# A change to a kernel

A Trainium2 kernel in raw Bass. Each change is traced through the code before it is run; then its result is given, and at the end why.

## The inputs

From the reference program:

~~~python
D_MODEL = 1024
BATCH = 1
SEQ = 512
DEPTH = 2
GRID_W = 64
Q_BLOCK = 128
N_BRANCHES = 4
BRANCH_WIDTH = 256
A_Q_HEADS = 4
A_KV_HEADS = 2
A_HEAD_DIM = 64
ROPE_THETA = 10000.0
SSM_HEADS = 4
SSM_HEAD_DIM = 64
SSM_GROUPS = 2
SSM_STATE = 128
SSM_CONV = 5
SSM_CHUNK = 128
DIFF_HEADS = 4
DIFF_QK_DIM = 32
DIFF_V_DIM = 64
REL_BUCKETS = 32
REL_MAX_DIST = 128
SGU_GROUPS = 4
SGU_GROUP_DIM = 64
SGU_CHUNK = 128
N_EXPERTS = 16
EC_CAPACITY = 2
D_FF_EXPERT = 1024
PLE_DIM = 256
EPS = 1e-6
IN_SIZES = (
    A_Q_HEADS * A_HEAD_DIM, A_KV_HEADS * A_HEAD_DIM, A_KV_HEADS * A_HEAD_DIM,
    SSM_HEADS * SSM_HEAD_DIM, SSM_HEADS * SSM_HEAD_DIM,
    SSM_GROUPS * SSM_STATE, SSM_GROUPS * SSM_STATE, SSM_HEADS, SSM_HEADS,
    DIFF_HEADS * 2 * DIFF_QK_DIM, DIFF_HEADS * 2 * DIFF_QK_DIM, DIFF_HEADS * DIFF_V_DIM,
    2 * SGU_GROUPS * SGU_GROUP_DIM,
)
IN_WIDTH = sum(IN_SIZES)
CONV_CH = SSM_HEADS * SSM_HEAD_DIM + 2 * SSM_GROUPS * SSM_STATE
N_MIXERS = 2
def setup_inputs(seed=0):
    out = dict(first_inputs(seed))
    for name, value in second_inputs(seed + 1).items():
        if name != "x":
            out[name + "_2"] = value
    return out
def setup_inputs(seed=0):
    import zlib
    import numpy as np
    out = dict(_drawn_inputs(seed))
    spreads = {}
    factors = {'g_qnorm': 6.839, 'g_knorm': 6.635, 'd_skip': 2.954, 'g_ple': 3.607, 'ffn_conv_b_2': 2.77}
    for name, (base, spread) in spreads.items():
        noise = np.random.default_rng([zlib.crc32(name.encode()), seed]).standard_normal(out[name].shape)
        drawn = base * np.exp(spread * noise) if base else spread * noise
        out[name] = __import__('jax').numpy.asarray(drawn.astype(out[name].dtype))
    for name, factor in factors.items():
        out[name] = (out[name] * factor).astype(out[name].dtype)
    return out
~~~

## The kernel

This version passes the check below. Parts that the changes do not touch are left out, as marked.

~~~python
import math
from contextlib import ExitStack, contextmanager
import concourse.bass as bass
import numpy as np
from concourse import mybir
F32 = mybir.dt.float32
F32R = mybir.dt.float32r
ALU = mybir.AluOpType
ACT = mybir.ActivationFunctionType
AXX = mybir.AxisListType.X
P = 128
S = 512
D = 1024
TB = S // P
# ... lines 15 to 41 left out
    def inc(self):
        self.made += 1
        return self.sem, 1
# ... lines 45 to 47 left out
    def ge(self, n):
        return self.sem, self.base + n
    def own(self):
        return self.sem, self.made
class Order:
    def __init__(self, eng, done):
        self.eng, self.done = eng, done
    def __call__(self, ins):
        ins.then_inc(*self.done.inc())
        self.eng.wait_ge(self.done.sem, self.done.made)
class Signals:
# ... lines 59 to 68 left out
    def part(self):
# ... lines 70 to 85 left out
    def __init__(self, steps, n, act=None, dve=None):
        self.steps, self.n, self.act, self.dve, self.needs, self.step_needs = steps, n, act, dve, None, {}
class Ring:
    def __init__(self, v, ctx, size, raw_slots, at=None):
        nc, sig = v.nc, v.sig
# ... lines 91 to 113 left out
        for at, src in srcs:
# ... lines 115 to 117 left out
    def high(self, act, n):
# ... lines 119 to 125 left out
        act.activation(self.w_hi[n % 2][:, 0:e], self.raw[n % self.RAW][:, 0:e], ACT.Copy).then_inc(*self.hi_made.inc())
    def rest(self, dve, n):
# ... lines 128 to 132 left out
        dve.tensor_tensor(self.w_lo[n % 2][:, 0:e], self.raw[n % self.RAW][:, 0:e], self.w_hi[n % 2][:, 0:e].bitcast(F32),
                          ALU.subtract).then_inc(*self.lo_made.inc())
class Dense:
    def __init__(self, v, ctx, tiles, raw_slots=3, banks=None, at=None, ring=None, first_banks=()):
        self.v, self.tiles = v, tiles
        sig = v.sig
# ... lines 139 to 150 left out
        self.bank, self.before, last_in = [], [], {}
# ... lines 152 to 176 left out
    def run(self, pool=None, after_load=None, side=None, lead=None, tail=None, following=()):
        v, tiles, first, flat, ring, n0 = self.v, self.tiles, self.first, self.flat, self.ring, self.n0
        act_n, dve_n, count = self.act_n, self.dve_n, len(self.tiles)
        nc, sig = v.nc, v.sig
# ... lines 181 to 309 left out
        def first_tile_by_rows(pe, n):
# ... lines 311 to 322 left out
            for kt in range(KT):
                pe.wait_ge(*lead.lo_done.ge(kt + 1))
                for out, steps in groups:
                    st, mv, of_w = steps[kt]
                    ins = pe.matmul(out, st[not of_w], mv[of_w], start=False, stop=(kt == KT - 1))
                    if kt == KT - 1:
                        last.append(ins)
            for i, ins in enumerate(last):
                ins.then_inc(*summed.inc())
# ... lines 332 to 376 left out
        for k, bank in enumerate(self.bank):
            v.bank_taken[id(bank)] = [act_took.ge(act_n[k]), dve_took.ge(dve_n[k])]
        sig.stage_end()
class Norm:
    tile, raw, behind, low_weights_second = 0, False, 0, False
    def __init__(self, v, turn, gains, sq, dense=None, groups=None):
        def sig(name):
            return v.sig(f"{name}{turn}")
        self.v, self.gains, self.sq, self.bank = v, gains, sq, v.ps[7]
# ... lines 386 to 438 left out
    def low(self, dve):
        v = self.v
        for kt in range(KT):
            dve.wait_ge(*self.hi_done.ge(kt + 1))
            dve.tensor_tensor(v.h_lo[:, kt, :], v.h_plain[:, kt, :], v.h_hi[:, kt, :].bitcast(F32), ALU.subtract).then_inc(*self.lo_done.inc())
# ... lines 444 to 467 left out
    def act_main(self, act):
        v = self.v
        for kt in range(KT):
            act.wait_ge(*self.scaled.ge(kt + 1))
            act.activation(v.h_hi[:, kt, :], v.h_plain[:, kt, :], ACT.Copy).then_inc(*self.hi_done.inc())
# ... lines 473 to 475 left out
class RawNorm(Norm):
    raw = True
    def __init__(self, v, turn, gains, sq, dense, groups, at, rows_at, low_at=None):
# ... lines 479 to 491 left out
    def raw_high(self, act, kt):
        act.wait_ge(*self.added(kt))
        act.activation(self.raw_hi[:, kt, :], self.v.x[:, kt, :], ACT.Copy, scale=self.gains[:, kt:kt + 1]).then_inc(*self.raw_high_done.inc())
    def raw_rest(self, dve, kt):
        dve.wait_ge(*self.raw_high_to(kt + 1))
        dve.scalar_tensor_tensor(out=self.raw_lo[:, kt, :], in0=self.v.x[:, kt, :], scalar=self.gains[:, kt:kt + 1], in1=self.raw_hi[:, kt, :].bitcast(F32),
                                 op0=ALU.mult, op1=ALU.subtract).then_inc(*self.raw_rest_done.inc())
# ... lines 499 to 537 left out
    def act_main(self, act):
        act.wait_ge(*self.rows.ge(1))
        act.activation(self.rows_kept[:], self.bank[:], ACT.Copy).then_inc(*self.rows_copied.inc())
# ... lines 541 to 557 left out
class RouterNorm(Norm):
# ... lines 559 to 561 left out
    def gain_router(self, dve):
        v = self.v
        dve.tensor_tensor(v.w_router[:], v.w_router[:], self.gains.unsqueeze(2).to_broadcast([P, KT, 16]), ALU.mult).then_inc(*self.gained.inc())
# ... lines 565 to 589 left out
class StartNorm(Norm):
# ... lines 591 to 610 left out
    def act_main(self, act):
        v = self.v
        super().act_main(act)
        for i in range(2):
            act.activation(v.rel_wide[:, i * S:(i + 1) * S], v.ps[3 + i][:], ACT.Copy).then_inc(*v.sig("rel_copied").inc())
class DoubleNorm(Norm):
# ... lines 617 to 619 left out
    def part(self, pe, kt):
# ... lines 621 to 652 left out
    def pe_before_tile(self, pe):
        self.part(pe, KT - 1).then_inc(*self.summed.inc())
# ... lines 655 to 663 left out
class RawDoubleNorm(RawNorm, DoubleNorm):
# ... lines 665 to 683 left out
    def sums(self, pe):
        self.part(pe, KT - 2)
        self.part(pe, KT - 1).then_inc(*self.summed.inc())
# ... lines 687 to 691 left out
    nc, sig = v.nc, v.sig
# ... lines 693 to 722 left out
def copy_to(dst):
    return lambda act, ps: act.activation(dst, ps[:, 0:dst.shape[-1]], ACT.Copy)
# ... lines 725 to 737 left out
class SmallValues:
    def __init__(self, v, layer):
        self.v, self.layer = v, slice(layer, layer + 1)
# ... lines 741 to 750 left out
    def act(self, act):
        v, c, prods, exps = self.v, self.v.col, self.prods, self.exps
        act.wait_ge(*prods.ge(2))
        act.activation(v.small[:, 2:3], v.small[:, 0:1], ACT.Exp).then_inc(*exps.inc())
        act.activation(v.small[:, 3:4], v.small[:, 1:2], ACT.Exp).then_inc(*exps.inc())
        act.activation(v.expa[:], c("a_log"), ACT.Exp).then_inc(*exps.inc())
# ... lines 757 to 767 left out
        at = COLS["conv_w"][0]
        dve.tensor_scalar(v.conv_half[:], v.cols[:, at:at + 36], 0.5, None, ALU.mult)
    def dve_lambda(self, dve):
# ... lines 771 to 773 left out
        order(dve.tensor_tensor(v.small[:, 4:5], v.small[:, 3:4], v.small[:, 2:3], ALU.subtract))
        order(dve.tensor_tensor(v.neg_lam, v.small[:, 4:5], c("lam_init")[:, 0:1], ALU.subtract))
def start_stage(v, norm, x_loaded):
    nc, sig = v.nc, v.sig
    W, K = REL_W, 1024
    v.rel_scratch = nc.dram_tensor("rel_scratch", [4, P * W], F32, kind="Internal").ap()
    def place(name, shape, at):
        return nc.alloc_sbuf_tensor_at(name, shape, F32, offset=v.layer_base + at)
    v.rel_wide, onehot, table = place("rel_wide", [P, W], 84 * K), place("bucket_onehot", [32, W], 64 * K), place("rel_table", [32, P], 68 * K)
# ... lines 783 to 826 left out
class MixerWork:
# ... lines 828 to 832 left out
    def __init__(self, v):
        nc, sig = v.nc, v.sig
        K = 1024
        def place(name, shape, at, dt=F32):
            return nc.alloc_sbuf_tensor_at(v.name(name), shape, dt, offset=v.layer_base + at)
        self.v, self.sig = v, sig
        self.br_hi, self.br_lo = place("branch_hi", [P, 8, S], 0, F32R), place("branch_lo", [P, 8, S], 16 * K, F32R)
# ... lines 840 to 844 left out
        self.xbc, self.z = place("xbc", [P, 6, S + 4], xbc_at), place("z", [P, 2, S], z_at)
        self.acc = place("merged", [P, KT, S], acc_at)
        self.gate = [place(f"gate{i}", [P, S], gate_at + 2 * K * i) for i in range(3)]
        self.m_hi, self.m_lo = place("merged_hi", [P, KT, S], e_at, F32R), place("merged_lo", [P, KT, S], e_at + 16 * K, F32R)
        self.uv = place("uv", [P, 4, S], xbc_at)
        self.ws, self.bs = place("w_spatial_t", [P, 4, P], xbc_at + 8 * K), place("b_spatial", [P, 2, P], xbc_at + 10 * K)
        self.v_tok = place("v_tok", [P, TB, 256], z_at)
        self.rel = place("rel_bias", [P, 4, 896], acc_at)
        self.dval, self.dq = place("dval", [P, TB, 256], acc_at + 14 * K), place("dq", [P, 2, S], acc_at + 18 * K)
        self.dk, self.o_c = place("dk", [P, 2, S], 0), place("o_c", [P, 2, S], 16 * K)
        self.conv_acc = [place(f"conv_acc{i}", [P, S], 2 * K * i) for i in range(2)]
        self.q, self.kd, self.kf, self.val = (place("q", [P, 2, S], e_at), place("k_twice", [P, 2, S], e_at + 4 * K), place("k", [P, S], e_at + 8 * K),
                                              place("val", [P, TB, P], e_at + 10 * K))
        places = [[e_at + 12 * K + 8 * K * i + 2 * K * r for r in range(4)] for i in range(2)] + [[8 * K, 10 * K, 24 * K, 26 * K]]
        self.probs = [[place(f"probs{i}{r}", [P, S], at) for r, at in enumerate(row)] for i, row in enumerate(places)]
        self.turned = [place(f"probs_t{j}", [P, TB, P], e_at + 28 * K + 2 * K * j) for j in range(2)]
        self.nmax = [place(f"nmax{i}", [P, 4], e_at + 32 * K + 64 * i) for i in range(4)]
        self.total = [place(f"total{i}", [P, 8], e_at + 32 * K + 64 * i + 32) for i in range(4)]
        self.cos, self.sin = place("cos", [P, S], 20 * K), place("sin", [P, S], 22 * K)
# ... lines 864 to 870 stand in the diff
        at = e_at + 8 * K
# ... lines 872 to 878 stand in the diff
    def branch(self, n, i):
        return self.br_hi[:, 2 * n + i, :], self.br_lo[:, 2 * n + i, :]
    def order(self, eng, ins):
        s = self.sig("mixer_order")
        ins.then_inc(*s.inc())
        eng.wait_ge(s.sem, s.made)
    def pe_mid(self, pe, slot):
# ... lines 886 to 889 left out
    def pe(self, pe, slot):
# ... lines 891 to 922 left out
        if slot == 54:
            self.ssm_g(pe, 1)
        for j, at in enumerate(self.SSM):
            if slot == at + 6:
                self.ssm_products(pe, j)
                self.ssm_from_states(pe, j)
        for j, at in enumerate(self.SSM):
# ... lines 930 to 937 stand in the diff
        for kind, units in (("diff", self.DIFF), ("gqa", self.GQA)):
            for u, (_, _, _, second, _) in enumerate(units):
                if second == slot:
                    self.copy_turned(act, kind, u, 1)
    def act(self, act, slot):
        for k, at in enumerate(self.CONV_GATE):
            if slot == at:
# ... lines 945 to 980 left out
            self.diff_high(act)
        if slot == 25:
            self.dt_log(act)
        if slot == 44:
            self.ssm_x_copy(act)
        if slot == 46:
            self.ssm_b_copy(act)
# ... lines 988 to 996 stand in the diff
            self.roots(act, "y_norm", 1, 256, self.decay[0:1], (self.v.ps[4],))
        if slot == 70:
            self.y_high(act)
    def dve(self, dve, slot):
        if slot == 5:
            self.sgu_scale(dve)
        if slot == 7:
# ... lines 1004 to 1006 left out
        for u, (at, norm, _, _, _) in enumerate(self.DIFF):
            if at == slot:
                self.diff_maxima(dve, u)
        for u, (at, norm, _, _, _) in enumerate(self.DIFF):
            if norm == slot:
                self.diff_normalise(dve, u)
        for u, (at, norm, _, _, out) in enumerate(self.GQA):
# ... lines 1014 to 1033 left out
                self.convolve(dve, k)
        if slot == 24:
            self.diff_low(dve)
        if slot == 27:
            self.dt_end(dve)
        for j, at in enumerate(self.SSM):
            if slot == at + 6:
# ... lines 1041 to 1046 stand in the diff
        for j, at in enumerate(self.SSM):
            if slot == at:
                self.ssm_operands(dve, j)
        if slot == 69:
            self.y_scale(dve)
        if slot == 70:
            self.y_low(dve)
    def pool(self, pool):
        sig = self.sig
# ... lines 1056 to 1072 stand in the diff
            last = pe.matmul(self.v.ps[2][:], ones[:], self.pair_sq[i][:], start=(i == 0), stop=(i == n - 1))
        last.then_inc(*self.sig(name + "_summed").inc())
    def roots(self, act, name, n, width, tiles, banks):
        summed, logs, rstd = (self.sig(name + s) for s in ("_summed", "_logs", "_rstd"))
        for i in range(n):
            act.wait_ge(*summed.ge(i + 1))
            act.activation(tiles[i][:], banks[i][:], ACT.Ln, scale=1.0 / width, bias=self.v.eps[:, 0:1]).then_inc(*logs.inc())
        for i in range(n):
            act.wait_ge(*logs.ge(i + 1))
            act.activation(tiles[i][:], tiles[i][:], ACT.Exp, scale=-0.5).then_inc(*rstd.inc())
# ... lines 1083 to 1097 left out
    def sgu_copy(self, act):
        for i in range(2):
            act.wait_ge(*self.sig("sgu_turned").ge(i + 1))
            act.activation(self.v_tok[:, :, i * P:(i + 1) * P], self.v.ps[3 + i][:].rearrange("p (b c) -> p b c", b=TB), ACT.Copy).then_inc(*self.sig("sgu_copied").inc())
# ... lines 1102 to 1110 left out
    def sgu_gate(self, dve):
        for i in range(2):
            dve.wait_ge(*self.sig("sgu_mixed").ge(i + 1))
            o = self.uv[:, 2 + i, :]
            self.order(dve, dve.tensor_tensor(o.rearrange("p (b t) -> p b t", b=TB), self.v.ps[5 + i][:].rearrange("p (b t) -> p b t", b=TB),
                                              self.bs[:, i:i + 1, :].to_broadcast([P, TB, P]), ALU.add))
            dve.tensor_tensor(o, o, self.uv[:, i, :], ALU.mult).then_inc(*self.sig("sgu_gated").inc())
    def sgu_high(self, act):
        for i in range(2):
            act.wait_ge(*self.sig("sgu_gated").ge(i + 1))
            act.activation(self.branch(3, i)[0], self.uv[:, 2 + i, :], ACT.Copy).then_inc(*self.sig("sgu_hi").inc())
    def sgu_low(self, dve):
        for i in range(2):
            hi, lo = self.branch(3, i)
            dve.wait_ge(*self.sig("sgu_hi").ge(i + 1))
            dve.tensor_tensor(lo, self.uv[:, 2 + i, :], hi.bitcast(F32), ALU.subtract).then_inc(*self.sig("sgu_lo").inc())
    def diff_scores(self, pe, u):
        b, qb = divmod(u, TB)
# ... lines 1129 to 1133 left out
        for r in range(4):
            rows = slice(32 * r, 32 * r + 32)
            pe.matmul(self.v.ps[4 + r][:], self.dq[rows, b, qb * P:(qb + 1) * P], self.dk[rows, b, :], start=True, stop=True).then_inc(*self.sig("diff_scored").inc())
    def diff_maxima(self, dve, u):
        b, qb = divmod(u, TB)
# ... lines 1139 to 1147 left out
    def diff_exps(self, act, u):
        for r in range(4):
            p = self.probs[u % 3][r][:]
            act.wait_ge(*self.sig("diff_maxed").ge(4 * u + r + 1))
            act.activation(p, p, ACT.Exp, bias=self.nmax[u % 3][:, r:r + 1], scale=-1.0, accum_out=self.total[u % 3][:, r:r + 1]).then_inc(*self.sig("diff_exped").inc())
# ... lines 1153 to 1173 left out
    def copy_turned(self, act, kind, u, j):
# ... lines 1175 to 1177 left out
        act.activation(self.turned[j][:], self.v.ps[2][:].rearrange("p (k q) -> p k q", q=P), ACT.Copy).then_inc(*self.sig(kind + "_copied").inc())
# ... lines 1179 to 1184 left out
    def val_copy(self, act):
        act.wait_ge(*self.sig("val_turned").ge(1))
        act.activation(self.val[:], self.v.ps[2][:].rearrange("p (b c) -> p b c", b=TB), ACT.Copy).then_inc(*self.sig("val_copied").inc())
    def values(self, pe, kind, u, val):
        b, qb = divmod(u, TB)
# ... lines 1190 to 1204 left out
    def diff_take(self, act, b):
        act.wait_ge(*self.sig("diff_pv").ge(TB * (b + 1)))
        act.activation(self.o_c[:, b, :], self.v.ps[3][:], ACT.Copy).then_inc(*self.sig("diff_taken").inc())
# ... lines 1208 to 1222 left out
    def diff_high(self, act):
        for i in range(2):
            act.wait_ge(*self.sig("diff_scaled").ge(i + 1))
            act.activation(self.branch(2, i)[0], self.o_c[:, i, :], ACT.Copy).then_inc(*self.sig("diff_hi").inc())
    def diff_low(self, dve):
        for i in range(2):
            hi, lo = self.branch(2, i)
            dve.wait_ge(*self.sig("diff_hi").ge(i + 1))
            dve.tensor_tensor(lo, self.o_c[:, i, :], hi.bitcast(F32), ALU.subtract).then_inc(*self.sig("diff_lo").inc())
# ... lines 1232 to 1250 left out
    def rope(self, dve):
# ... lines 1252 to 1254 left out
        for i, x in enumerate(self.qk_blocks()):
# ... lines 1256 to 1259 left out
            ins = dve.tensor_tensor(x, a, b, ALU.add)
            ins.then_inc(*self.sig("roped").inc())
            dve.wait_ge(*self.sig("roped").ge(i + 1))
    def keys_twice(self, act):
        act.wait_ge(*self.sig("roped").ge(1))
        for g in range(2):
            for r in range(2):
                act.activation(self.kd[64 * r:64 * r + 64, g, :], self.kf[64 * g:64 * g + 64, :], ACT.Copy).then_inc(*self.sig("keys_twice").inc())
    def gqa_scores(self, pe, u):
        b, qb = divmod(u, TB)
# ... lines 1270 to 1276 left out
        for j in range(2):
            rows = slice(64 * j, 64 * j + 64)
# ... lines 1279 to 1285 left out
    def gqa_exps(self, act, u):
# ... lines 1287 to 1290 left out
        for j in range(2):
            act.wait_ge(*self.sig("gqa_maxed").ge(2 * u + j + 1))
            act.activation(self.probs_of("gqa", u, j)[:], self.v.ps[4 + 2 * (u % 2) + j][:], ACT.Exp, bias=self.nmax[u % 4][:, j:j + 1],
# ... lines 1294 to 1301 left out
    def gqa_high(self, act, b):
        act.wait_ge(*self.sig("gqa_pv").ge(TB * (b + 1)))
        act.wait_ge(*self.sig("conv_gated").ge(6))
        act.activation(self.branch(0, b)[0], self.v.ps[3][:], ACT.Copy).then_inc(*self.sig("gqa_hi").inc())
    def gqa_low(self, dve, b):
        hi, lo = self.branch(0, b)
        dve.wait_ge(*self.sig("gqa_hi").ge(b + 1))
        dve.tensor_tensor(lo, self.v.ps[3][:], hi.bitcast(F32), ALU.subtract).then_inc(*self.sig("gqa_taken").inc())
    def convolve(self, dve, k):
# ... lines 1311 to 1315 left out
        for j in range(1, 5):
            ins = dve.scalar_tensor_tensor(out=acc, in0=self.xbc[:, k, j:j + S], scalar=cw[:, 5 * k + j:5 * k + j + 1], in1=acc, op0=ALU.mult, op1=ALU.add)
            if j < 4:
                self.order(dve, ins)
        ins.then_inc(*self.sig("conv_done").inc())
# ... lines 1321 to 1327 left out
    def dt_start(self, dve):
        dve.wait_ge(*self.dense.group_done(11))
        self.order(dve, dve.tensor_tensor(self.u[:], self.u[:], self.v.col("dt_bias").unsqueeze(1).to_broadcast([P, TB, 8]), ALU.add))
        dve.scalar_tensor_tensor(out=self.r1[:], in0=self.u[:], scalar=-1.0, in1=self.u[:], op0=ALU.mult, op1=ALU.max).then_inc(*self.sig("dt_dve").inc())
    def dt_exp(self, act):
        act.wait_ge(*self.sig("dt_dve").ge(1))
        act.activation(self.e1[:], self.r1[:], ACT.Exp, scale=-1.0).then_inc(*self.sig("dt_act").inc())
# ... lines 1335 to 1340 left out
    def dt_end(self, dve):
        r1 = self.r1[:]
        dve.wait_ge(*self.sig("dt_act").ge(2))
        self.order(dve, dve.tensor_scalar(r1, r1, 1.0, 1e-30, ALU.subtract, ALU.max))
# ... lines 1345 to 1349 left out
        dve.scalar_tensor_tensor(out=self.dta[:], in0=self.dt[:], scalar=-1.0, in1=self.v.expa[:].unsqueeze(1).to_broadcast([P, TB, 8]),
                                 op0=ALU.mult, op1=ALU.mult).then_inc(*self.sig("dta_ready").inc())
# ... lines 1352 to 1362 left out
    def ssm_x_copy(self, act):
        act.wait_ge(*self.sig("gqa_taken").ge(2))
        for i in range(2):
            act.wait_ge(*self.sig("ssm_x_turned").ge(i + 1))
            act.activation(self.x_tok[:, :, i * P:(i + 1) * P], self.v.ps[4 + i][:].rearrange("p (b c) -> p b c", b=TB), ACT.Copy).then_inc(*self.sig("ssm_x_copied").inc())
# ... lines 1368 to 1372 left out
    def ssm_b_copy(self, act):
        for g in range(2):
            act.wait_ge(*self.sig("ssm_b_turned").ge(g + 1))
            act.activation(self.b_tok[:, :, g * P:(g + 1) * P], self.v.ps[6 + g][:].rearrange("p (b c) -> p b c", b=TB), ACT.Copy).then_inc(*self.sig("ssm_b_copied").inc())
    def ssm_g(self, pe, g):
# ... lines 1378 to 1381 left out
        for b in range(TB):
            t = slice(b * P, (b + 1) * P)
            last = pe.matmul(self.v.ps[2][:, t], self.block(2 + g)[:, t], self.block(4 + g)[:, t], start=True, stop=True)
        last.then_inc(*self.sig("ssm_g").inc())
    def ssm_sums(self, pe):
        pe.wait_ge(*self.sig("dta_ready").ge(1))
        pe.wait_ge(*self.sig("ssm_tables").ge(16))
# ... lines 1389 to 1397 stand in the diff
        dve.wait_ge(*self.sig("ssm_g").ge(g + 1))
        if j >= 1:
            dve.wait_ge(*self.sig("weights_ready").ge(2 * j))
        dve.tensor_tensor(self.gm[:].rearrange("p (b l) -> p b l", b=TB), self.v.ps[2][:].rearrange("p (b l) -> p b l", b=TB),
                          self.v.tri[:, d:d + 1, :].to_broadcast([P, TB, P]), ALU.mult).then_inc(*self.sig("g_masked").inc())
        dve.wait_ge(*self.sig("ssm_x_copied").ge(2))
        dve.wait_ge(*self.sig("decays_ready").ge(1))
        if j >= 2:
            dve.wait_ge(*self.sig("y_summed").ge(j - 1))
        at = 4 * d + 2 * g
        x_dt = self.x_dt[j % 2][:].rearrange("p b (h q) -> p b h q", h=2)
        self.order(dve, dve.tensor_tensor(x_dt, self.x_tok[:, :, g * P:(g + 1) * P].rearrange("p b (h q) -> p b h q", h=2),
                                          self.dt[:, :, at:at + 2].unsqueeze(3).to_broadcast([P, TB, 2, 64]), ALU.mult))
        if j >= 1:
            dve.wait_ge(*self.sig("states_summed").ge(j))
        to_end = self.decays[:, 16 * d:16 * d + 16].rearrange("p (b h) -> p b h", b=TB)[:, :, 2 * g:2 * g + 2]
# ... lines 1414 to 1449 stand in the diff
        if j >= 1:
            pe.wait_ge(*self.sig("states_ready").ge(j))
        for m, b in enumerate(self.chunks(d)):
            last = pe.matmul(self.v.ps[7][:, m * P:(m + 1) * P], self.b_tok[:, b, g * P:(g + 1) * P], self.x_end[:, b, :], start=True, stop=True)
        last.then_inc(*self.sig("states_summed").inc())
    def ssm_carry(self, dve, j):
        g, d = divmod(j, 2)
# ... lines 1457 to 1461 left out
        for m in (1, 2):
            for i in range(2):
                at = 32 + self.chunks(d)[m] * 8 + 4 * d + 2 * g + i
                q = slice(i * 64, i * 64 + 64)
                ins = dve.scalar_tensor_tensor(out=prev[:, m, q], in0=prev[:, m - 1, q], scalar=self.decays[:, at:at + 1],
                                               in1=src[:, m * P + i * 64:m * P + i * 64 + 64], op0=ALU.mult, op1=ALU.add)
                if m == 1 or i == 0:
                    self.order(dve, ins)
        ins.then_inc(*self.sig("states_ready").inc())
    def ssm_weigh(self, dve, j):
        for i in range(2):
            dve.wait_ge(*self.sig("decay_exp").ge(2 * j + i + 1))
            dve.tensor_tensor(self.decay[i][:], self.decay[i][:], self.gm[:], ALU.mult).then_inc(*self.sig("weights_ready").inc())
    def ssm_products(self, pe, j):
        g, d = divmod(j, 2)
        pe.wait_ge(*self.sig("weights_ready").ge(2 * j + 2))
        if j == 0:
            pe.wait_ge(*self.sig("decays_ready").ge(1))
        if j == 2:
            pe.wait_ge(*self.sig("y_finished").ge(1))
        for b in range(TB):
            for i in range(2):
                last = pe.matmul(self.v.ps[3][64 * i:64 * i + 64, b * P:(b + 1) * P], self.x_dt[j % 2][:, b, 64 * i:64 * i + 64],
                                 self.decay[i][:, b * P:(b + 1) * P], start=(d == 0 and b == 0), stop=(d == 1 and b == TB - 1))
        last.then_inc(*self.sig("y_summed").inc())
    def ssm_from_states(self, pe, j):
        g, d = divmod(j, 2)
# ... lines 1489 to 1493 left out
        for m, b in enumerate(self.chunks(d)):
            t = slice((b + 1 - 2 * d) * P, (b + 2 - 2 * d) * P)
            last = pe.matmul(self.v.ps[6][:, t], self.prev[:, m, :], self.block(4 + g)[:, t], start=True, stop=True)
        last.then_inc(*self.sig("y_off_summed").inc())
    def ssm_off(self, dve, j):
        g, d = divmod(j, 2)
        lo, hi = (P, S) if d == 0 else (0, S - P)
        off = self.from_start[d][:, lo:hi]
# ... lines 1502 to 1507 left out
        dve.wait_ge(*self.sig("y_summed").ge(j + 1))
        self.order(dve, dve.scalar_tensor_tensor(out=y[:], in0=self.block(g), scalar=self.v.col("d_skip")[:, g:g + 1], in1=self.v.ps[3][:], op0=ALU.mult, op1=ALU.add))
        dve.wait_ge(*self.sig("y_off_ready").ge(j + 1))
        self.order(dve, dve.tensor_tensor(y[:, P:S], y[:, P:S], self.from_start[0][:, P:S], ALU.add))
        self.order(dve, dve.tensor_tensor(y[:, 0:S - P], y[:, 0:S - P], self.from_start[1][:, 0:S - P], ALU.add))
        dve.scalar_tensor_tensor(out=y[:], in0=y[:], scalar=0.5, in1=self.z[:, g, :], op0=ALU.mult, op1=ALU.mult).then_inc(*self.sig("y_finished").inc())
    def y_square(self, act):
        act.wait_ge(*self.sig("y_finished").ge(2))
        act.wait_ge(*self.sig("y_summed").ge(4))
        for g in range(2):
            act.activation(self.decay[g][:], self.y[g][:], ACT.Square).then_inc(*self.sig("y_squared").inc())
    def y_squares(self, pe):
        pe.wait_ge(*self.sig("y_squared").ge(2))
        for g in range(2):
            last = pe.matmul(self.v.ps[4][:], self.v.ones[:], self.decay[g][:], start=(g == 0), stop=(g == 1))
        last.then_inc(*self.sig("y_norm_summed").inc())
    def y_scale(self, dve):
        dve.wait_ge(*self.sig("y_norm_rstd").ge(1))
        for g in range(2):
            dve.scalar_tensor_tensor(out=self.y[g][:], in0=self.y[g][:], scalar=self.v.col("g_ssm")[:, g:g + 1], in1=self.decay[0][:],
                                     op0=ALU.mult, op1=ALU.mult).then_inc(*self.sig("y_scaled").inc())
    def y_high(self, act):
        for g in range(2):
            act.wait_ge(*self.sig("y_scaled").ge(g + 1))
            act.activation(self.branch(1, g)[0], self.y[g][:], ACT.Copy).then_inc(*self.sig("y_hi").inc())
    def y_low(self, dve):
        for g in range(2):
            hi, lo = self.branch(1, g)
            dve.wait_ge(*self.sig("y_hi").ge(g + 1))
            dve.tensor_tensor(lo, self.y[g][:], hi.bitcast(F32), ALU.subtract).then_inc(*self.sig("y_lo").inc())
# ... lines 1538 to 1540 left out
def mixer(v, lead, turn):
    nc, sig, layer = v.nc, v.sig, v.layer
# ... lines 1543 to 1549 left out
    def scaled_query(b):
        return lambda act, ps: act.activation(m.dq[:, b, :], ps[:], ACT.Copy, scale=32.0 ** -0.5)
    def channel_to(k):
        def take(act, ps):
            if k == 0:
                act.wait_ge(*sig("sgu_lo").ge(2))
            return act.activation(m.xbc[:, k, 2:S + 2], ps[:], ACT.Copy)
# ... lines 1557 to 1565 left out
    def diff_values_and_step(tb):
        def take(act, ps):
            act.activation(m.u[:, tb, :], ps[:, 256:264], ACT.Copy)
            return act.activation(m.dval[:, tb, :], ps[:, 0:256], ACT.Copy)
# ... lines 1570 to 1581 left out
    def merge(i, n, blk):
        def take(dve, ps):
# ... lines 1584 to 1591 left out
            return dve.scalar_tensor_tensor(out=m.m_lo[:, blk, :], in0=acc, scalar=0.5, in1=m.m_hi[:, blk, :].bitcast(F32), op0=ALU.mult, op1=ALU.subtract)
# ... lines 1593 to 1606 left out
    def side_loads(sp, n):
        if n == 2 and v.layer.start == 0:
            v.small_values.load(sp)
            sp.wait_ge(*sig("rel_copied").ge(2))
            for h in range(4):
                dst = v.rel_scratch[h:h + 1, :].rearrange("a (p r w) -> (a p) r w", r=4, w=REL_W)
                sp.dma_start(dst, v.rel_wide[32 * h:32 * h + 32, :].unsqueeze(1).to_broadcast([32, 4, REL_W])).then_inc(*v.rel_stored.dma())
# ... lines 1614 to 1616 left out
        if n == 3:
# ... lines 1618 to 1623 left out
            sp.dma_start(m.strict[:], v.io["c_strict"]).then_inc(*sig("ssm_tables").dma())
# ... lines 1625 to 1643 left out
    after = RouterNorm(v, turn, v.gain("g_moe"), v.h_plain, dense, range(len(dense.flat) - KT, len(dense.flat)))
# ... lines 1645 to 1651 left out
class PleProducts:
# ... lines 1653 to 1682 left out
    def keep(self, act, kt):
# ... lines 1684 to 1686 left out
        act.activation(self.kept[:, kt, :], self.banks[kt][:], ACT.Copy).then_inc(*self.copied.inc())
# ... lines 1688 to 1697 left out
    K = 1024
# ... lines 1699 to 1701 left out
class ExpertLoads:
# ... lines 1703 to 1718 left out
    def here(self, g):
        s = self.landing(g)
        return s.sem, s.base + 16 * ((g - 1) // self.RING + 1 if g else 1)
def moe(v, loads, norm, products, small):
    nc, sig = v.nc, v.sig
# ... lines 1724 to 1732 left out
    with ctx:
# ... lines 1734 to 1794 left out
        def vector_router(dve):
# ... lines 1796 to 1803 left out
            dve.tensor_tensor(lg[:], lg[:], few[:, 0, :].unsqueeze(2).to_broadcast([P, TB, NE]), ALU.add).then_inc(*shifted.inc())
# ... lines 1805 to 1807 left out
            dve.tensor_tensor(aff[:], aff[:], few[:, 2, :].unsqueeze(2).to_broadcast([P, TB, NE]), ALU.mult).then_inc(*normed.inc())
# ... lines 1809 to 1836 left out
        def vector_pair(dve, i):
# ... lines 1838 to 1849 left out
            for h in range(2):
                dve.wait_ge(*(at(front, i, 3) if h == 0 else at(used, i, NT)))
                ps, part = v.ps[6 + h][:].rearrange("p (k s) -> p k s", s=P), slice(4 * h, 4 * h + 4)
                dve.tensor_scalar(ye_hi[:, part, :], ps, weight[i % 2][:], None, ALU.mult).then_inc(y_high.sem, 1)
                dve.wait_ge(*at(y_high, i, h + 1))
                dve.scalar_tensor_tensor(out=ye_lo[:, part, :], in0=ps, scalar=weight[i % 2][:], in1=ye_hi[:, part, :].bitcast(F32),
                                         op0=ALU.mult, op1=ALU.subtract).then_inc(y_ready.sem, 1)
        def scalar_router(act):
# ... lines 1858 to 1862 left out
            act.activation(aff[:], lg[:], ACT.Exp).then_inc(*exped.inc())
            act.wait_ge(*turned.ge(1))
            act.activation(aff_t[0], v.ps[5][0:NE, :], ACT.Copy).then_inc(*t_copied.inc())
# ... lines 1866 to 1868 left out
            for n in range(8):
                h, tb = divmod(n, TB)
                act.wait_ge(*x_turned.ge(n + 1))
                act.activation(in_blocks(xs[:, tb, h * S:(h + 1) * S]), apart(x_bank(n)), ACT.Copy, scale=v.rstd[:, tb:tb + 1]).then_inc(*xs_ready.inc())
# ... lines 1873 to 1878 left out
        def scalar_pick_scatter(act, i):
            act.wait_ge(*at(oh_turned, i, 1))
            act.activation(onehot_t[i % 2][:], v.ps[4][:], ACT.Copy).then_inc(oh_t_ready.sem, 1)
        def scalar_turned(act, i, h):
            act.wait_ge(*at(h_turned, i, h + 1))
            act.activation(hid_t[:, h * 4:(h + 1) * 4, :], v.ps[2 * h][:].rearrange("p (k s) -> p k s", s=P), ACT.Copy).then_inc(h_taken.sem, 1)
# ... lines 1885 to 1940 left out
        def tensor_weights(pe, i, m, kh, lhs, banks):
# ... lines 1942 to 1949 left out
            if m == 1 and kh == 1:
                for q in quarters:
                    pe.wait_ge(*loads.here(i * NT + 4 * m + q))
# ... lines 1953 to 1957 left out
            else:
                for q in quarters:
                    pe.wait_ge(*loads.here(i * NT + 4 * m + q))
# ... lines 1961 to 2043 left out
        K = 1024
# ... lines 2045 to 2096 left out
def ple(v, lead, turn, following, next_norm):
    nc, sig, layer = v.nc, v.sig, v.layer
    def place(name, shape, at):
        return nc.alloc_sbuf_tensor_at(v.name(name), shape, F32, offset=v.layer_base + at * 1024)
# ... lines 2101 to 2116 left out
    after = next_norm(sq, dense, range(KT))
# ... lines 2118 to 2125 left out
def ffn(v, layer, lead, following, next_norm):
    nc, sig = v.nc, v.sig
    FB = 22
# ... lines 2129 to 2131 left out
    with ExitStack() as ctx:
# ... lines 2133 to 2139 left out
        steps = FB // 2
# ... lines 2141 to 2150 left out
        for s in range(steps):
# ... lines 2152 to 2168 left out
            def pre_act(act, s=s, i=i):
# ... lines 2170 to 2172 left out
                for b in range(2):
                    act.activation(y_hi[i][b][:], vacc[i][b][:], ACT.Copy).then_inc(*hi_done.inc())
            def pre_dve(dve, s=s, i=i):
                for b in range(2):
                    dve.wait_ge(*hi_done.ge(2 * s + b + 1))
                    dve.tensor_tensor(y_lo[i][b][:], vacc[i][b][:], y_hi[i][b][:].bitcast(F32), ALU.subtract).then_inc(*lo_done.inc())
# ... lines 2179 to 2202 left out
        after = next_norm(v.h_plain, dense, range(len(dense.flat) - KT, len(dense.flat)))
        dense.run(lead=lead, tail=after, following=following)
        return after
class ForgettingAttention:
    def __init__(self, v, ctx, dense_done):
        nc, sig = v.nc, v.sig
# ... lines 2209 to 2283 left out
    def exps(self, act, u):
        keys = (self.units[u][2] + 1) * P
        for j in range(2):
            p = self.probs[u % 3][j][:, 0:keys]
            act.wait_ge(*self.maxed.ge(2 * u + j + 1))
            act.activation(p, p, ACT.Exp, bias=self.nmax[u % 3][:, j:j + 1], scale=-1.0, accum_out=self.total[u % 3][:, j:j + 1]).then_inc(*self.exped.inc())
# ... lines 2290 to 2306 left out
    def copies(self, act, u):
# ... lines 2308 to 2310 left out
        for j in range(2):
            act.wait_ge(*self.probs_turned.ge(2 * u + j + 1))
            act.activation(self.turned[u % 2][j][:, 0:nk, :], self.t_ps[j][:, 0:nk * P].rearrange("p (k q) -> p k q", q=P), ACT.Copy).then_inc(*self.copied.inc())
# ... lines 2314 to 2326 left out
    def take_high(self, act, u):
        act.wait_ge(*self.pv_done.ge(u + 1))
        act.activation(self.o_hi[:, u // 4, :], self.o_ps[:], ACT.Copy).then_inc(*self.hi_taken.inc())
    def take_low(self, dve, u):
        n = u // 4
        dve.wait_ge(*self.hi_taken.ge(n + 1))
        dve.tensor_tensor(self.o_lo[:, n, :], self.o_ps[:], self.o_hi[:, n, :].bitcast(F32), ALU.subtract).then_inc(*self.lo_taken.inc())
def fox_first(v):
    return [[(0, w_rows(v.io["att_w_in_2"][0], at, 256))] for at in (D, 0)]
def fox(v, lead, following, next_norm):
    nc, sig = v.nc, v.sig
# ... lines 2338 to 2341 left out
    with ExitStack() as ctx:
# ... lines 2343 to 2362 left out
        def forget_sums(dve):
# ... lines 2364 to 2369 left out
            dve.tensor_tensor_scan(t[1][:], t[2][:], v.ones[0:H, 0:1].to_broadcast([H, S]), 0.0, ALU.add, ALU.mult).then_inc(*rows_ready.inc())
        def forget_logs(act):
            act.wait_ge(*f_dve.ge(1))
            act.activation(t[1][:], t[1][:], ACT.Exp, scale=-1.0).then_inc(*f_act.inc())
            act.wait_ge(*f_act.ge(1))
            act.activation(t[2][:], t[1][:], ACT.Ln, bias=v.ones[0:H, 0:1]).then_inc(*f_act.inc())
        def constants_r(act):
            act.activation(a.ident_r[:], v.ident[:], ACT.Copy).then_inc(*constants.inc())
            act.activation(a.mask_r[:], v.mask[:], ACT.Copy).then_inc(*constants.inc())
# ... lines 2379 to 2395 left out
        def forget_rows(sp, n):
# ... lines 2397 to 2401 left out
            if n >= 4 and (n - 4) % 3 == 0 and g < 4:
                if g >= 2:
                    sp.wait_ge(*a.maxed.ge(16 * (g - 1)))
                for i in range(4):
                    h = 4 * g + i
                    sp.dma_start(a.rows[g % 2][:, i, :], scratch[h:h + 1, :].to_broadcast([P, S])).then_inc(*a.rows_in.dma())
        dense = Dense(v, None, tiles, banks=v.ps[0:3], ring=v.ring, first_banks=v.ps[3:5])
        after = next_norm(v.h_plain, dense, range(len(dense.flat) - KT, len(dense.flat)))
        dense.run(after_load=forget_rows, side=a, lead=lead, tail=after, following=following)
        return after
class GatedRecurrence:
    C, NCH = 64, 8
    def __init__(self, v, ctx, dense_done):
        nc, sig = v.nc, v.sig
# ... lines 2416 to 2428 left out
        self.decay, self.lb, self.gain = sb("chunk_decays", [P, 2, self.NCH]), sb("lower_bound", [P, 4, 8]), sb("gain_half", [P, 8])
# ... lines 2430 to 2439 left out
    def steps(self, slot):
# ... lines 2441 to 2497 left out
    def sums(self, dve, g):
        for i in range(2):
# ... lines 2500 to 2506 left out
            dve.tensor_tensor(self.eend[i][:].rearrange("p (n c) -> p n c", c=self.C), bv[:, :, self.C - 1:self.C].to_broadcast([P, self.NCH, self.C]),
                              bv, ALU.subtract).then_inc(*self.b_ok.inc())
            self.order(dve, dve.tensor_scalar(self.f[:, i, :], self.f[:, i, :], -1.0, 1.0, ALU.mult, ALU.add))
    def exps(self, act, g):
        for i in range(2):
# ... lines 2512 to 2515 left out
            act.activation(self.eb[i][:], self.b_sum[:, i, :], ACT.Exp).then_inc(*self.e_ok.inc())
            act.activation(self.enb[i][:], self.b_sum[:, i, :], ACT.Exp, scale=-1.0).then_inc(*self.e_ok.inc())
            act.activation(self.eend[i][:], self.eend[i][:], ACT.Exp).then_inc(*self.e_ok.inc())
# ... lines 2519 to 2526 left out
    def order(self, dve, ins):
        ins.then_inc(*self.order_sig.inc())
# ... lines 2529 to 2545 left out
    def copy_k_state(self, act, h):
# ... lines 2547 to 2549 left out
        act.activation(self.ks_t[h % 2][:], self.kt_ps[:].rearrange("p (b d) -> p b d", b=TB), ACT.Copy).then_inc(*self.ktc_ok.inc())
    def mask(self, dve, h):
# ... lines 2552 to 2554 left out
        dve.tensor_tensor(self.masked[h % 2][:], self.a_ps[:].rearrange("p (b c) -> p b c", b=TB),
                          self.v.chunk_tri[:].unsqueeze(1).to_broadcast([P, TB, P]), ALU.mult).then_inc(*self.m_ok.inc())
# ... lines 2557 to 2568 left out
    def states(self, dve, h):
# ... lines 2570 to 2575 left out
        for n in range(1, self.NCH - 1):
            ins = dve.scalar_tensor_tensor(out=st[:, n + 1, :], in0=st[:, n, :], scalar=self.decay[:, i, n:n + 1],
# ... lines 2578 to 2580 left out
        ins.then_inc(*self.st_ok.inc())
# ... lines 2582 to 2594 left out
    def take_out(self, act, h):
# ... lines 2596 to 2600 left out
        act.activation(self.o[:, i, :], self.o_ps[:], ACT.Copy).then_inc(*self.oc_ok.inc())
# ... lines 2602 to 2604 left out
    def roots(self, act, g):
# ... lines 2606 to 2608 left out
        for h in (2 * g, 2 * g + 1):
            act.wait_ge(*self.ln_ok.ge(h + 1))
            act.activation(self.rs[h % 2][:], self.rs[h % 2][:], ACT.Exp, scale=-0.5).then_inc(*self.rstd_ok.inc())
# ... lines 2612 to 2617 left out
    def take_high(self, act, h):
        act.wait_ge(*self.scaled.ge(h + 1))
        act.activation(self.o_hi[:, h, :], self.o[:, h % 2, :], ACT.Copy).then_inc(*self.hi_taken.inc())
    def take_low(self, dve, h):
        dve.wait_ge(*self.hi_taken.ge(h + 1))
        dve.tensor_tensor(self.o_lo[:, h, :], self.o[:, h % 2, :], self.o_hi[:, h, :].bitcast(F32), ALU.subtract).then_inc(*self.lo_taken.inc())
def hgrn_first(v):
    return [[(0, w_rows(v.io["hgrn_w_in_2"][0], at, 256))] for at in (0, D)]
def hgrn(v, lead, following, next_norm):
    nc, sig = v.nc, v.sig
    w, w_out = v.io["hgrn_w_in_2"][0], v.io["hgrn_w_out_2"][0]
    c = v.col2
    with ExitStack() as ctx:
# ... lines 2631 to 2633 left out
        def bounds_act(act):
            act.wait_ge(*lbs.ge(1))
            act.activation(lb[:, 0, :], lb[:, 0, :], ACT.Exp).then_inc(*exps.inc())
            act.activation(lb[:, 1, :], lb[:, 1, :], ACT.Exp).then_inc(*exps.inc())
        def bounds_dve(dve):
            v.order(dve.tensor_tensor(lb[:, 2, :], c("lb0"), c("lb1"), ALU.max))
            v.order(dve.tensor_tensor(lb[:, 0, :], c("lb0"), lb[:, 2, :], ALU.subtract))
            dve.tensor_tensor(lb[:, 1, :], c("lb1"), lb[:, 2, :], ALU.subtract).then_inc(*lbs.inc())
# ... lines 2642 to 2677 left out
        after = next_norm(v.h_plain, dense, range(len(dense.flat) - KT, len(dense.flat)))
# ... lines 2679 to 2690 left out
        v.sig = Signals(nc, ctx)
        def sb(n, shape, dt=F32):
            return ctx.enter_context(nc.sbuf_tensor(n, shape, dt))
        v.ps = [ctx.enter_context(nc.psum_tensor(f"bank{i}", [P, S], F32)) for i in range(8)]
# ... lines 2695 to 2704 left out
        v.tri = sb("triangles", [P, 2, P])
# ... lines 2706 to 2776 left out
def shape_constants():
# ... lines 2778 to 2794 left out
    half, j = (i % 64) // 32, i % 16
# ... lines 2796 to 2822 left out
        at, wd = COLS[n]
# ... lines 2824 to 2844 left out
        at, wd = COLS2[n]
# ... lines 2846 to 2866 left out
~~~

## The check

Each version is built for the chip and then run in the instruction-level simulator with its race detector on. The run must end, and the outputs must be finite and agree with the reference within bounds. A version can fail by a data race, a semaphore race, a deadlock, NaN or inf, wrong values, a read of memory that it has not written, or a refusal by the build. The simulator fills memory that was never written with NaN and refuses most reads of bytes that still belong to an earlier tile.

## Change 1, to the kernel above

~~~diff
--- before.py
+++ after.py
@@ -864,7 +864,7 @@
         self.strict = place("strict_triangles", [P, 2, P], 4 * K)
         self.u, self.e1, self.l1, self.r1, self.dt, self.dta = (place(n, [P, TB, 8], 5 * K + 128 * i) for i, n in enumerate(
             ("dt_raw", "dt_exp", "dt_log", "dt_rest", "dt", "dta")))
-        self.decays = place("ssm_decays", [P, 64], 5 * K + 768)
+        self.decays, self.cum = place("ssm_decays", [P, 64], 5 * K + 768), place("ssm_log_decays", [P, 2, TB, 4], 5 * K + 128)
         self.sq = [place("squares0", [P, S], 6 * K), place("squares1", [P, S], z_at), place("squares2", [P, S], z_at + 2 * K)]
         self.pair_sq = [self.sq[0], self.kf]
         self.x_tok, self.b_tok = place("x_tok", [P, TB, 256], e_at), place("b_tok", [P, TB, 256], e_at + 4 * K)
@@ -872,7 +872,6 @@
         self.x_dt = [place(f"x_dt{i}", [P, TB, P], at + 2 * K * i) for i in range(2)]
         self.x_end, self.gm = place("x_end", [P, TB, P], at + 4 * K), place("g_masked", [P, S], at + 6 * K)
         self.from_start = [place(f"from_start{i}", [P, S], at + 8 * K + 2 * K * i) for i in range(2)]
-        self.steps = [place(f"decay_steps{i}", [P, TB, P], at + 12 * K + 2 * K * i) for i in range(2)]
         self.decay = [place(f"decay{i}", [P, S], at + 16 * K + 2 * K * i) for i in range(2)]
         self.y = [place(f"y{g}", [P, S], at + 20 * K + 2 * K * g) for g in range(2)]
         self.prev = place("prev_state", [P, 3, P], 6 * K)
@@ -930,8 +929,6 @@
             if slot == at + 2:
                 self.ssm_rows(pe, j)
                 self.ssm_states(pe, j)
-            if slot == at + 3:
-                self.ssm_start_rows(pe, j)
         if slot == 68:
             self.y_squares(pe)
     def act_mid(self, act, slot):
@@ -988,9 +985,8 @@
             self.ssm_decays(act)
         for j, at in enumerate(self.SSM):
             if slot == at + 2:
+                self.ssm_start_exp(act, j)
                 self.ssm_exps(act, j)
-            if slot == at + 3:
-                self.ssm_start_exp(act, j)
         if slot == 67:
             self.y_square(act)
         if slot == 68:
@@ -1041,6 +1037,7 @@
                 self.ssm_off(dve, j)
         for j, at in enumerate(self.SSM):
             if slot == at + 2:
+                self.ssm_exponents(dve, j)
                 self.ssm_carry(dve, j)
             if slot == at + 4:
                 self.ssm_weigh(dve, j)
@@ -1056,17 +1053,6 @@
         pool.wait_ge(*sig("sgu_lo").ge(2))
         pool.memset(self.xbc[:, :, 0:2], 0.0).then_inc(*sig("pads_zeroed").inc())
         pool.memset(self.xbc[:, :, S + 2:S + 4], 0.0).then_inc(*sig("pads_zeroed").inc())
-        pool.wait_ge(*sig("ssm_tables").ge(16))
-        pool.wait_ge(*sig("dta_ready").ge(1))
-        pool.wait_ge(*sig("ssm_x_copied").ge(2))
-        for j in range(4):
-            g, d = divmod(j, 2)
-            for i in range(2):
-                if j >= 1:
-                    pool.wait_ge(*sig("decay_rows").ge(2 * j - 1 + i))
-                at = 4 * d + 2 * g + i
-                pool.tensor_tensor(self.steps[i][:], self.strict[:, d:d + 1, :].to_broadcast([P, TB, P]),
-                                   self.dta[:, :, at:at + 1].to_broadcast([P, TB, P]), ALU.mult).then_inc(*sig("decay_steps_ready").inc())
     def sum_squares(self, pe, name, n, ones):
         pe.wait_ge(*self.sig(name + "_squared").ge(n))
         for i in range(n):
@@ -1389,9 +1375,11 @@
         pe.wait_ge(*self.sig("gqa_taken").ge(2))
         for d in range(2):
             pe.matmul(self.v.ps[3][:, 16 * d:16 + 16 * d], self.strict[:, d, :], self.dta[:, :, 4 * d:4 * d + 4], start=True, stop=True)
+            pe.matmul(self.v.ps[3][:, 64 + 16 * d:80 + 16 * d], self.v.tri[:, d, :], self.dta[:, :, 4 * d:4 * d + 4], start=True, stop=True)
         pe.matmul(self.v.ps[3][:, 32:64], self.v.ones[:], self.dta[:], start=True, stop=True).then_inc(*self.sig("decay_sums").inc())
     def ssm_decays(self, act):
         act.wait_ge(*self.sig("decay_sums").ge(1))
+        act.activation(self.cum[:].rearrange("p d b h -> p (d b h)"), self.v.ps[3][:, 64:96], ACT.Copy)
         act.activation(self.decays[:], self.v.ps[3][:, 0:64], ACT.Exp).then_inc(*self.sig("decays_ready").inc())
     def ssm_operands(self, dve, j):
         g, d = divmod(j, 2)
@@ -1414,36 +1402,40 @@
         dve.tensor_tensor(self.x_end[:].rearrange("p b (h q) -> p b h q", h=2), x_dt, to_end.unsqueeze(3).to_broadcast([P, TB, 2, 64]),
                           ALU.mult).then_inc(*self.sig("x_end_ready").inc())
     def ssm_rows(self, pe, j):
-        d = j % 2
+        g, d = divmod(j, 2)
         if j == 0:
             pe.wait_ge(*self.sig("ssm_b_copied").ge(2))
         else:
             pe.wait_ge(*self.sig("start_exp").ge(j))
+            pe.wait_ge(*self.sig("exponents_ready").ge(2 * j))
         for i in range(2):
-            pe.wait_ge(*self.sig("decay_steps_ready").ge(2 * j + i + 1))
+            at = 4 * d + 2 * g + i
             for b in range(TB):
-                last = pe.matmul(self.v.ps[4 + i][:, b * P:(b + 1) * P], self.steps[i][:, b, :], self.v.tri[:, d, :], start=True, stop=True)
+                last = pe.matmul(self.v.ps[4 + i][:, b * P:(b + 1) * P], self.dta[:, b, at:at + 1].to_broadcast([P, P]), self.v.tri[:, d, :], start=True, stop=True)
             last.then_inc(*self.sig("decay_rows").inc())
+    def ssm_exponents(self, dve, j):
+        g, d = divmod(j, 2)
+        dve.wait_ge(*self.sig("decays_ready").ge(1))
+        if j >= 1:
+            dve.wait_ge(*self.sig("y_summed").ge(j))
+        for i in range(2):
+            dve.wait_ge(*self.sig("decay_rows").ge(2 * j + i + 1))
+            for b in range(TB):
+                part, here = slice(b * P, (b + 1) * P), self.cum[:, d, b, 2 * g + i:2 * g + i + 1]
+                ins = dve.tensor_scalar(self.decay[i][:, part], self.v.ps[4 + i][:, part], here, here, ALU.min, ALU.subtract)
+            ins.then_inc(*self.sig("exponents_ready").inc())
     def ssm_exps(self, act, j):
-        if j >= 1:
-            act.wait_ge(*self.sig("y_summed").ge(j))
         for i in range(2):
-            act.wait_ge(*self.sig("decay_rows").ge(2 * j + i + 1))
-            act.activation(self.decay[i][:], self.v.ps[4 + i][:], ACT.Exp).then_inc(*self.sig("decay_exp").inc())
-    def ssm_start_rows(self, pe, j):
-        g, d = divmod(j, 2)
-        pe.wait_ge(*self.sig("decay_exp").ge(2 * j + 1))
-        for b in range(TB):
-            for i in range(2):
-                at = 4 * d + 2 * g + i
-                last = pe.matmul(self.v.ps[4][64 * i:64 * i + 64, b * P:(b + 1) * P], self.dta[:, b, at:at + 1].to_broadcast([P, 64]), self.v.tri[:, d, :],
-                                 start=True, stop=True)
-        last.then_inc(*self.sig("start_rows").inc())
+            act.wait_ge(*self.sig("exponents_ready").ge(2 * j + i + 1))
+            act.activation(self.decay[i][:], self.decay[i][:], ACT.Exp).then_inc(*self.sig("decay_exp").inc())
     def ssm_start_exp(self, act, j):
-        act.wait_ge(*self.sig("start_rows").ge(j + 1))
+        act.wait_ge(*self.sig("decay_rows").ge(2 * j + 2))
         if j >= 2:
             act.wait_ge(*self.sig("y_finished").ge(1))
-        act.activation(self.from_start[j % 2][:], self.v.ps[4][:], ACT.Exp).then_inc(*self.sig("start_exp").inc())
+        for i in range(2):
+            half = slice(64 * i, 64 * i + 64)
+            ins = act.activation(self.from_start[j % 2][half, :], self.v.ps[4 + i][half, :], ACT.Exp)
+        ins.then_inc(*self.sig("start_exp").inc())
     def ssm_states(self, pe, j):
         g, d = divmod(j, 2)
         pe.wait_ge(*self.sig("x_end_ready").ge(j + 1))
~~~

### Trace

1. The diff, in order.
 - `self.cum` is placed at 5K+128, shape [P,2,TB,4].
 - `self.steps` is removed.
 - PE drops `ssm_start_rows` at slot at+3.
 - ACT runs `ssm_start_exp` and then `ssm_exps` at at+2.
 - DVE gains `ssm_exponents` at at+2, before `ssm_carry`.
 - Pool loses three waits and eight products, with semaphore `decay_steps_ready`.
 - `ssm_sums` adds two matmuls into ps[3] columns 64:96, and `ssm_decays` adds a copy into `cum`.
 - `ssm_rows` uses a broadcast `dta` as stationary operand and waits on `exponents_ready`.
 - `ssm_exponents` reads ps[4], ps[5] and `cum`, and writes `decay`.
 - `ssm_exps` becomes in place.
 - `ssm_start_exp` reads half of ps[4] and half of ps[5]; `start_rows` disappears.

2. Space of `cum`. It holds 2*4*4*4 = 128 bytes, from 5K+128 to 5K+256. In the enumerated tuple, index 1 is `dt_exp`, exactly those bytes. Is `e1` still needed? `dt_exp` writes it and `dt_log` runs at slot 25. `dt_end` waits `dt_act` ≥ 2 and ends with `dta_ready`. PE waits `dta_ready` before `decay_sums`, and ACT waits that before writing `cum`. Every earlier DVE or ACT use up to `dta_ready` is therefore ordered. The later owner of 4K..8K is `branch(1, g)`, written by `y_high` after `y_scaled`, hence after every `ssm_exponents`. The overlay closes.

3. The ps[3] layout. For d=0 the new matmul fills 64:80, for d=1 80:96; the existing ones fill 0:16, 16:32 and 32:64. Each has `start=True` with a single step. The Trainium skill's PSUM page says such a start clears bits over the bank but leaves data, so neighbouring finished columns survive. Column 64+16d+4b+h matches `"p d b h -> p (d b h)"`. The last matmul carries `decay_sums`, and matmuls complete in program order. `ssm_products` at j=0 still waits `decays_ready` before overwriting ps[3].

4. The `cum` copy has no increment; the following ACT instruction does. ACT is a strict FIFO, and the passing `diff_values_and_step` publishes its unsignalled `m.u` copy through the next copy's increment in the same way. DVE waits `decays_ready` ≥ 1 before reading `cum`. The consumer is covered on those printed terms.

5. Arithmetic, forward direction. The old row was sum over k of strict[k,m]·dta[k]·tri[k,l]. With tri as k≤l and strict as k>m, this is C_l − C_m for l≥m and 0 otherwise. The new row matmul gives C_l on all 128 rows; the column matmul gives C_m. Since `dta` is negative, l>m gives C_l below C_m, so `min` keeps C_l and the subtraction gives C_l − C_m. For l<m, `min` gives C_m and the result is 0. Backward mirrors this. The table definitions are left out, but `to_end` built from `strict` and `from_start` from `tri` agree with this reading. No positive exponent is made, so exp cannot overflow.

6. Index check. j=0: g=0, d=0, at=0,1 and `cum[:,0,b,0/1]`. j=1: at=4,5 and `cum[:,1,b,0/1]`. j=3: g=1, d=1, at=6,7 and `cum[:,1,b,2/3]`. All match. Rounding grows because two large cumulative sums are subtracted; the fp32 error scales with |C| and stays small unless |C| is extreme. The size of C and the bounds are not printed.

7. Operands. `dta[:, b, at:at+1].to_broadcast([P, P])` is the removed stationary form widened from 64 to 128. `here` is an fp32 [P,1] used twice, so the scalar dtypes agree. The tensor input is one PSUM operand and the output is SBUF. The ACT halves start at partitions 0 and 64. All are legal.

8. Removed waits. Pool's `ssm_tables` and `dta_ready` waits are both present on PE in `ssm_sums`, which precedes `ssm_rows`. The `ssm_x_copied` wait protected `steps`, now gone. At j=0 PE waits `ssm_b_copied` ≥ 2, and on ACT that copy follows the x copies out of ps[4] and ps[5].

9. Reuse of ps[4], ps[5]. For j=1 PE waits `start_exp` ≥ 1 and `exponents_ready` ≥ 2, so both readers of j=0 are done. For j=3 the values are 3 and 6. Two increments per j match. `y_squares` comes after `y_finished`, which follows the last exponents on DVE. Ordered.

10. `decay` buffers. At j≥1 DVE waits `y_summed` ≥ j, so PE's products of j−1 have read them. At j=0 the bytes are e_at+24K and +26K, formerly `probs[1][2]` and `[3]`; waits on `decay_rows` and `decays_ready` put DVE behind the earlier PE and ACT users. ACT waits `exponents_ready` 2j+i+1, DVE weighs after `decay_exp`. Closed.

11. `from_start`. j=0 and 1 overwrite it after `decay_rows` 2 and 4; j=2 and 3 wait `y_finished` ≥ 1. Head i is rows 64i to 64i+63, and every row of ps[4+i] is the same, so the half slices equal the old 64-row outputs.

12. Cycle test. At j=1 DVE needs `y_summed` 1, which needs weights of j=0. `ssm_operands` at slot at(j) already waits `weights_ready` 2j, so that weighing is earlier on DVE. PE `ssm_rows(1)` waits on the j=0 exponents and the j=0 `start_exp` only. On DVE, exponents precede carry; on PE, rows precede states. At j=2 ACT needs `y_finished` 1, issued at the earlier unit's at+6, and that block precedes the at+2 loop. No cycle is seen; the SSM slot list is left out.

13. Can ACT and DVE meet in one bank? After `decay_rows` 2j+2, ACT reads ps[4][0:64] while DVE may read ps[4][:, part], and nothing orders the two. These are two reads, so no value depends on their order. The Trainium skill's PSUM page counts two reading engines on one bank × quadrant as a collision on silicon. This exposure stays open; whether the check's detector counts a pair of reads is not shown.

14. Weighing. Every write has an ordered reader, the algebra holds, and no cycle shows. The riskiest new access is the pair of unordered reads in step 13; for data, `exponents_ready` and `start_exp` in `ssm_rows` close those banks. The forecast is a pass, with the bank conflict as main alternative and cancellation error second.

Verdict before the run: it passes the check (chance of passing: 69 in 100).

### Result

The version failed with a data race.

~~~text
PsumBankConflict: PSUM bank conflict (core 0): Activation READ(bank4) and the earlier DVE READ(bank4) both use PSUM bank 4, partitions 0-31, and nothing orders them: the earlier instruction is DVE instruction #323 and engine Activation is only synchronized with DVE instructions through #313.
Prior Instruction I-1586 : DVE TensorScalarPtr out=[dt.float32@decay0_1_210_set+384:[[512, 128], [1, 128]]] in=[dt.float32@bank4_set+384:[[512, 128], [1, 128]], dt.float32@ssm_log_decays_1_198_set+12:[[32, 128], [1, 1]], dt.float32@ssm_log_decays_1_198_set+12:[[32, 128], [1, 1]]] op0=AluOpType.min reverse0=False op1=AluOpType.subtract reverse1=False apply_transpose=False is_tensor_scalar_addr=False is_scalar_tensor_tensor=False is_tensor_tensor_scan=False negate_second_output=False  update:S[exponents_ready]++1
Current Instruction I-866 : ACT Activation wait:S[decay_rows]>=2 out=[dt.float32@from_start0_1_208_set:[[512, 64], [1, 512]]] in=[dt.float32@bank4_set:[[512, 64], [1, 512]], 0, 1, 0] func=ActivationFunctionType.Exp 
~~~

## Trying a fix

Step 13 found this. The DVE read in the message, #323, is the `TensorScalarPtr` of `ssm_exponents` at i=0, b=3 (bank4+384); the Activation read is `ssm_start_exp`, held only by `decay_rows`>=2. A repair must put that ACT read after both units' DVE reads, bank 5 included.

~~~diff
--- before.py
+++ after.py
@@ -1431,4 +1431,5 @@
     def ssm_start_exp(self, act, j):
         act.wait_ge(*self.sig("decay_rows").ge(2 * j + 2))
+        act.wait_ge(*self.sig("exponents_ready").ge(2 * j + 2))
         if j >= 2:
             act.wait_ge(*self.sig("y_finished").ge(1))
~~~

The count 2j+2 arrives after the last DVE read of both banks, so neither ACT half can meet one. The next DVE reads need new rows, which PE writes only after `start_exp`. `ssm_exponents` of j needs no `start_exp` of j, and `ssm_exps` already reaches the same count, so no cycle appears. What remains is a hidden fault: rounding in C_l − C_m, or an old owner of the `decay` bytes in left-out lines. Both look less likely than a pass. Chance of passing: 88 in 100.

The patched version passed the check.

The try's word "must" is too strong: putting DVE's reads after `start_exp` would also keep the two readers apart. The run confirms the wait on `exponents_ready` as the cure, and `cum` raised no complaint; the patched version was not run on a chip. The kept `decay_rows` wait is now redundant, as is the `exponents_ready` wait in `ssm_rows`, since `start_exp` implies it. What it gives up is overlap: ACT's read of `ps[4]` also waits for DVE's reads of `ps[5]`, where a wait per half would do.

## Why change 1 failed

The deciding rule stands in the message and on the Trainium skill's PSUM page: two engines in one bank × quadrant collide, reads against reads included. Before the change ACT alone read the decay rows in these banks, and PE refilled `ps[4]` after `decay_exp`. That page measured status 1004 and mostly wrong read data, so on a chip the values can be wrong when the two reads overlap in time (not run).

The trace in hindsight. Step 13 found the exact pair and then played it down: "These are two reads, so no value depends on their order." The PSUM page cited in that step says colliding readers mostly get wrong data. The step also named `ps[4]` alone; DVE's reads of `ps[5]` and ACT's read of its partitions 64 to 127 were just as unordered. It was also left open whether the detector counts two reads; the check's text does not say, but the page gives the bank × quadrant rule for reads too.

Step 14 then weighed a certain lack of ordering as an alternative to a pass. What it offered for the data, the `exponents_ready` and `start_exp` waits in `ssm_rows`, orders PE's refill after both readers and says nothing about the readers between themselves.

Step 4 rested partly on the passing code's habit for the unsignalled `cum` copy. The patched version keeps that copy and passed.

Step 1 counts three waits lost on Pool. The diff removes a fourth, on `decay_rows` inside the loop; it guarded `steps`, which is gone, so the miscount did no harm.

To carry over. When a change gives a PSUM bank a second reader on another of ScalarE and VectorE, look for waits that order one reader after the other, directly or through a third engine; if both only wait on the matmul that filled the bank, they can collide in every quadrant they share.
